# A change to a kernel

A Trainium2 kernel in raw Bass. Each change is traced through the code before it is run; then its result is given, and at the end why.

## The inputs

From the reference program:

~~~python
D_MODEL = 1024
BATCH = 1
SEQ = 256
DEPTH = 2
N_A_LAYERS = DEPTH // 2
N_B_LAYERS = DEPTH - N_A_LAYERS
A_HEADS = 16
A_HEAD_DIM = D_MODEL // A_HEADS
MOBA_BLOCK = 256
MOBA_TOPK = 3
MOBA_QCHUNK = 64
B_HEADS = 8
B_HEAD_DIM = D_MODEL // (2 * B_HEADS)
B_QBLOCK = 128
D_FF = 128 * (-(-8 * D_MODEL // (3 * 128)))
CONV_WIDTH = 3
ROPE_THETA = 500000.0
ROPE_FRACTION = 4
LN_EPS = 1e-5
SUBLN_EPS = 1e-5
DEEPNORM_ALPHA = (2 * DEPTH) ** 0.25
DEEPNORM_BETA = (8 * DEPTH) ** -0.25
kernel_name = "yoco_moba_diffattn_convffn_deepnorm"
_drawn_inputs = setup_inputs
def setup_inputs(seed: int = 0) -> dict:
    key = jax.random.key(seed)
    ks = jax.random.split(key, 16)
    D = D_MODEL
    f32 = jnp.float32
    nrm = lambda k, shape, s: jax.random.normal(k, shape, f32) * s
    x = jax.random.normal(ks[0], (BATCH, SEQ, D), f32)
    offsets = jax.random.randint(ks[1], (BATCH, 1), 0, 1024, dtype=jnp.int32)
    positions = offsets + jnp.arange(SEQ, dtype=jnp.int32)[None, :]
    qkv_scale = jnp.concatenate([jnp.ones((2 * D,), f32), jnp.full((D,), DEEPNORM_BETA, f32)])
    a_w_qkv = nrm(ks[2], (N_A_LAYERS, D, 3 * D), D ** -0.5) * qkv_scale
    a_w_o = nrm(ks[3], (N_A_LAYERS, D, D), D ** -0.5 * DEEPNORM_BETA)
    kv_scale = jnp.concatenate([jnp.ones((D,), f32), jnp.full((D,), DEEPNORM_BETA, f32)])
    w_kv_shared = nrm(ks[4], (D, 2 * D), D ** -0.5) * kv_scale
    b_w_q = nrm(ks[5], (N_B_LAYERS, D, D), D ** -0.5)
    b_w_o = nrm(ks[6], (N_B_LAYERS, D, D), D ** -0.5 * DEEPNORM_BETA)
    b_lambda = nrm(ks[7], (N_B_LAYERS, 4, B_HEAD_DIM), 0.1)
    b_subln_g = 1.0 + nrm(ks[8], (N_B_LAYERS, 2 * B_HEAD_DIM), 0.02)
    ln_g = 1.0 + nrm(ks[9], (DEPTH, 2, D), 0.02)
    ln_b = nrm(ks[10], (DEPTH, 2, D), 0.02)
    ffn_w_in = nrm(ks[11], (DEPTH, D, 2 * D_FF), D ** -0.5)
    ffn_conv_w = nrm(ks[12], (DEPTH, CONV_WIDTH, D_FF), CONV_WIDTH ** -0.5)
    ffn_conv_b = nrm(ks[13], (DEPTH, D_FF), 0.01)
    ffn_w_out = nrm(ks[14], (DEPTH, D_FF, D), D_FF ** -0.5 * DEEPNORM_BETA)
    return {"x": x, "positions": positions, "a_w_qkv": a_w_qkv, "a_w_o": a_w_o,
            "w_kv_shared": w_kv_shared, "b_w_q": b_w_q, "b_w_o": b_w_o,
            "b_lambda": b_lambda, "b_subln_g": b_subln_g, "ln_g": ln_g, "ln_b": ln_b,
            "ffn_w_in": ffn_w_in, "ffn_conv_w": ffn_conv_w, "ffn_conv_b": ffn_conv_b,
            "ffn_w_out": ffn_w_out}
def setup_inputs(seed=0):
    import zlib
    import numpy as np
    out = dict(_drawn_inputs(seed))
    spreads = {}
    factors = {'b_subln_g': 23.923, 'ffn_conv_b': 8.0}
    for name, (base, spread) in spreads.items():
        noise = np.random.default_rng([zlib.crc32(name.encode()), seed]).standard_normal(out[name].shape)
        drawn = base * np.exp(spread * noise) if base else spread * noise
        out[name] = __import__('jax').numpy.asarray(drawn.astype(out[name].dtype))
    for name, factor in factors.items():
        out[name] = (out[name] * factor).astype(out[name].dtype)
    return out
~~~

## The kernel

This version passes the check below. Parts that the changes do not touch are left out, as marked.

~~~python
import math
from contextlib import ExitStack
import concourse.bass as bass
import numpy as np
from concourse import mybir
F32 = mybir.dt.float32
F32R = mybir.dt.float32r
I32 = mybir.dt.int32
ALU = mybir.AluOpType
ACT = mybir.ActivationFunctionType
AX = mybir.AxisListType
P = 128
RAW_RING = 3
RING = 4
CHUNK = 2048
FIRST = 3
PIECES = 4
WARM_UP = (6, 2, 2)
X_ORDER = (0, 2, 1, 3)
BATCH, MOVED = 4, 12
HIDDEN = 4
MOVE_AHEAD = 6
COLUMNS = ((0, 0), (1, 0), (0, 1), (1, 1), (2, 0), (2, 1))
MASKED = -1e30
SUM_EPS = 1e-5
ROPE_THETA = 500000.0
TWO_PI = 2.0 * math.pi
ROUND = 1.5 * 2.0 ** 23
def two_pi_pieces():
    rest, pieces = TWO_PI, []
    for _ in range(3):
        e = math.floor(math.log2(rest)) - 11
        piece = math.floor(rest / 2.0 ** e) * 2.0 ** e
        pieces.append(piece)
        rest -= piece
    return pieces
STEPS = {
# ... lines 38 to 63 left out
PV_GROUPS = ((0, 1, 2, 3), (4, 5, 6, 7), (8, 9, 10, 11), (12, 13), (14, 15))
PAIR_GROUP = [n for n, heads in enumerate(PV_GROUPS) for _ in heads[::2]]
LAG = {"move": 3.0, "prob_move": 3.0}
TURN_FILLS = ("probT", "outT")
LANDING, FIRST_LANDING = (6.2, 5.6), {3: 9.5, 4: 12.5, 5: 15.5}
HOP = (0.57, 0.11)
PATIENCE = (
# ... lines 71 to 75 left out
TAKES = (
# ... lines 77 to 82 left out
def column(mat, g):
    return COLUMNS.index((mat, g))
def rank(cg):
    return sum(mat < 2 for mat, _ in COLUMNS[:cg])
def mixer_schedule(layer, first_chunk):
    A = layer == 0
    after = {}
    def add(step, *needs):
        after[step] = [n for n in needs if n in after]
# ... lines 92 to 111 left out
        for half in range(2):
# ... lines 113 to 126 left out
        for st in range(2):
# ... lines 128 to 138 left out
    for half in range(2):
# ... lines 140 to 178 left out
    for kt in range(8):
        for st in range(2):
# ... lines 181 to 233 left out
        engine, takes = STEPS[step[0]]
# ... lines 235 to 246 left out
        elif step[0] in ("qkT_out", "probT_out") or not A and step[0] == "out_lo":
            turn_bank_free = end[step]
    return order
def yoco_trunk(nc, x, positions, a_w_qkv, a_w_o, w_kv_shared, b_w_q, b_w_o, b_lambda, b_subln_g,
               ln_g, ln_b, ffn_w_in, ffn_conv_w, ffn_conv_b, ffn_w_out, out):
    SEQ, D = x.shape[1], x.shape[2]
    LAYERS = ln_g.shape[0]
    DFF = ffn_w_out.shape[1]
    ST, KT = SEQ // P, D // P
    FT = DFF // P
    GROUPS = FT // 2
    HALF = D // 2
    ALPHA = (2 * LAYERS) ** 0.25
    SCALE = 64 ** -0.5
    LAMBDA_INIT = 0.8 - 0.6 * math.exp(-0.3 * (LAYERS // 2))
    ROT = 8
    assert (SEQ, D, LAYERS, FT % 2) == (256, 1024, 2, 0)
    QKV_CHUNKS, WO_CHUNKS = 12, 4
    LAYER_CHUNKS = QKV_CHUNKS + WO_CHUNKS + 3 * GROUPS
    CHUNKS = LAYERS * LAYER_CHUNKS
    MAPS = 16
    POOL_SPLITS = {}
    for layer in range(LAYERS):
# ... lines 270 to 274 left out
    POOL_PARTS = [part for n in range(2 * LAYERS) for st in range(ST) for parts in POOL_SPLITS.get((n, st), ([], [])) for part in parts]
    POOL_CHUNKS = sorted({c for c, _ in POOL_PARTS})
    SHARED = LAYER_CHUNKS + 1
    BY_HALVES = [QKV_CHUNKS + WO_CHUNKS + 1, LAYER_CHUNKS, SHARED, LAYER_CHUNKS + QKV_CHUNKS + WO_CHUNKS + 1]
    def pool_count(c, half):
        return POOL_PARTS.index((c, half)) + 1
    def by_vector(c):
        return (c, 1) not in POOL_PARTS
# ... lines 283 to 286 left out
    def second_behind(i):
        if i == GROUPS - 1:
            return [GROUPS - 4, GROUPS - 3]
        return [i - 3] if i >= 3 else []
# ... lines 291 to 294 left out
    def ffn_chunk(layer, i, which):
        return layer * LAYER_CHUNKS + QKV_CHUNKS + WO_CHUNKS + ffn_order.index((i, which))
    IN_CHUNKS = {ffn_chunk(layer, i, h) for layer in range(LAYERS) for i in range(GROUPS) for h in range(2)}
    def raw_count(c):
        return sum(32 if n in IN_CHUNKS else 16 for n in range(c % RAW_RING, c + 1, RAW_RING))
    ffn_moves_ahead = {}
    for layer in range(LAYERS):
# ... lines 302 to 304 left out
    for layer in range(LAYERS):
# ... lines 306 to 313 left out
    def turned_column(layer, n):
        return [c for c in COLUMNS if c[0] < 2][n % 4], layer + n // 4
    def x_position(n, f):
        return X_ORDER.index(f) if n == 0 else f
    def pairs_of(n):
        return slice(PV_GROUPS[n][0] // 2, PV_GROUPS[n][-1] // 2 + 1)
    def pair_cols(n):
        pairs = len(PV_GROUPS[n]) // 2
        return out_bank[:, 0:pairs * SEQ].rearrange("p (k q) -> p k q", k=pairs)
    def proj_bank(cg, st):
        return wide[2 + st] if cg == 1 else wide[st]
    with ExitStack() as ctx:
        def sb(name, shape, dt=F32):
            return ctx.enter_context(nc.sbuf_tensor(name, shape, dt))
        def sem(name):
            return ctx.enter_context(nc.semaphore(name))
# ... lines 330 to 332 left out
        xs = sb("xs", [P, ST, D])
        xT = sb("xT", [P, 2, KT, SEQ], F32R)
        xT_hi, xT_lo = xT[:, 0, :, :], xT[:, 1, :, :]
# ... lines 336 to 374 left out
        minus_half = sb("minus_half", [P, ST])
        ident = sb("ident", [P, P])
        causal = [sb(f"causal{layer}", [P, 3 * P]) for layer in range(LAYERS)]
        pos_i = sb("pos_i", [P, ST], I32)
# ... lines 379 to 392 left out
        lam_exp = sb("lam_exp", [P, 2])
        neg_lam = sb("neg_lam", [P, 1])
        neg_lam_r = sb("neg_lam_r", [P, 2, ST])
        eps_sq = sb("eps_sq", [P, 4, ST])
        sub_g = sb("sub_g", [P, 1])
        sub_gain = sb("sub_gain", [P, 1])
        def bank(name):
            return ctx.enter_context(nc.psum_tensor(name, [P, 512], F32))
        wide = [bank(f"wide{b}") for b in range(4)]
        score_bank = [bank("score0"), bank("score1")]
        turn_bank = bank("turn")
        out_bank = bank("outb")
        side = [score_bank[0], score_bank[1], turn_bank, out_bank]
        in_banks = [side[0:2], side[2:4]]
        score_banks = score_bank + wide[2:4]
        raw_in = [sem(f"raw_in{s}") for s in range(RAW_RING)]
        hi_done, lo_done, chunk_used = sem("hi_done"), sem("lo_done"), sem("chunk_used")
        x_in = [sem(f"x_in{f}") for f in range(2 * ST)]
        pos_in, small_in, norm_in, out_stored = sem("pos_in"), sem("small_in"), sem("norm_in"), sem("out_stored")
        consts_done = sem("consts_done")
        angle_done, sines_done, lam_dot_done, lam_exp_done = (
            sem("angle_done"), sem("sines_done"), sem("lam_dot_done"), sem("lam_exp_done"))
        pool_step, dve_step = sem("pool_step"), sem("dve_step")
        xT_filled, xhi_done, xlo_done = sem("xT_filled"), sem("xhi_done"), sem("xlo_done")
        cols_filled, cols_drained = sem("cols_filled"), sem("cols_drained")
        first_half_done, proj_drained, rope_done = sem("first_half_done"), sem("proj_drained"), sem("rope_done")
        turn_filled, turn_drained, turned_done = sem("turn_filled"), sem("turn_drained"), sem("turned_done")
        prob_turned, prob_moved = sem("prob_turned"), [sem(f"prob_moved{n}") for n in range(2)]
        moved = {(mat, g): sem(f"moved_{'qk'[mat]}{g}") for mat in range(2) for g in range(2)}
        scores_done, max_done, exp_done, norm_done = (
            sem("scores_done"), sem("max_done"), sem("exp_done"), sem("norm_done"))
        pv_done, squares_done, eps_done, mean_sq_done, rms_done, head_done = (
            sem("pv_done"), sem("squares_done"), sem("eps_done"), sem("mean_sq_done"), sem("rms_done"), sem("head_done"))
        ohi_done, olo_done = sem("ohi_done"), sem("olo_done")
        y_done, var_done, std_done, norm_x_done = sem("y_done"), sem("var_done"), sem("std_done"), sem("norm_x_done")
        in_rows_done, in_turned, in_carried = sem("in_rows_done"), sem("in_turned"), sem("in_carried")
        stats_done, head_rows_done, zeros_done = sem("stats_done"), sem("head_rows_done"), sem("zeros_done")
        gained_done, scaled_done = sem("gained_done"), sem("scaled_done")
        first_in = [sem(f"first_in{c}") for c in range(FIRST)]
        piece_in = [sem(f"piece_in{q}") for q in range(PIECES - 1)]
        hi_pieces, lo_pieces, pool_lo_done = sem("hi_pieces"), sem("lo_pieces"), sem("pool_lo_done")
        tap_done, conv_done, gelu_done, hidden_done = sem("tap_done"), sem("conv_done"), sem("gelu_done"), sem("hidden_done")
        hhi_done, hlo_done = sem("hhi_done"), sem("hlo_done")
        half_hi_done, shared_lo_done = sem("half_hi_done"), sem("shared_lo_done")
        def carried(part):
            return in_moved.rearrange("p a (j s t) -> p j s a t", j=4, s=ST)[:, part]
        def by_quarters(tile):
            return tile.rearrange("p (s a t) -> p s a t", s=ST, a=4)
        block = ctx.enter_context(nc.Block())
        @block.sync
        def _(sp):
            def load_x(f):
                st, half = divmod(f, 2)
                cols = slice(half * HALF, (half + 1) * HALF)
                sp.dma_start(xs[:, st, cols], x[0, st * P:(st + 1) * P, cols]).then_inc(x_in[f], 16)
            def load_small():
                sp.dma_start(lam_in[:, :, :], bass.AP(tensor=b_lambda.tensor, offset=b_lambda.offset,
                                                          ap=[[0, P], [64, 4], [1, 64]])
                               ).then_inc(small_in, 16)
                sp.dma_start(sub_g[:, :], b_subln_g[0].rearrange("(p o) -> p o", o=1)).then_inc(small_in, 16)
                for layer in range(LAYERS):
                    sp.dma_start(conv_rows[0:3 * FT, layer, :],
                                   ffn_conv_w[layer].rearrange("t (j p) -> (t j) p", p=P)).then_inc(small_in, 16)
                    sp.dma_start(conv_rows[3 * FT:4 * FT, layer, :],
                                   ffn_conv_b[layer].rearrange("(j p) -> j p", p=P)).then_inc(small_in, 16)
            load_x(0)
            def move(layer, cg):
                mat, g = COLUMNS[cg]
                sp.wait_ge(turned_done, 4 * layer + rank(cg) + 1)
                for a in range(4):
                    into = headT[1][:, 4 * g + a, :] if mat else headT[0][:, 4 * g:4 * g + 4, 64 * a:64 * a + 64]
                    sp.dma_start(into,
                                 turned[32 * a:32 * a + 32, rank(cg) % 2, :, :]).then_inc(moved[mat, g], 16)
            def prob_move(n):
                sp.wait_ge(prob_turned, BATCH * (n + 1))
                if n == 1:
                    sp.wait_ge(prob_moved[0], 64)
                elif n == 2:
                    sp.wait_ge(pv_done, BATCH)
                for a in range(4):
                    part = slice(a * BATCH * 3 * 32, (a + 1) * BATCH * 3 * 32)
                    sp.dma_start(probsT_A[n % 2][:, part],
                                 prob_stage[n][32 * a:32 * a + 32].rearrange("p b s k q -> p b (s k q)")
                                 ).then_inc(prob_moved[n % 2], 16)
            def in_move(layer, i):
                t = GROUPS * layer + i
                sp.wait_ge(in_turned, ST * t + ST)
                for a in range(4):
                    sp.dma_start(in_moved[:, a, :], turned[32 * a:32 * a + 32, t % 2, :, :]).then_inc(in_carried, 16)
            def load(c, *parts):
# ... lines 483 to 495 left out
                slot = c % RAW_RING
                for into, src in parts:
                    sp.dma_start(into(raw[slot][:, :]), src).then_inc(raw_in[slot], 16)
            for layer in range(LAYERS):
                base = layer * LAYER_CHUNKS
# ... lines 501 to 532 left out
                def load_in(i):
                    for h in range(2):
                        load(ffn_chunk(layer, i, h),
                             *[(lambda r, w=w: r.rearrange("p (k w n) -> p k w n", k=4, w=2)[:, :, w, :],
                                w_in[:, 4 * h:4 * h + 4, w * DFF + i * 2 * P:w * DFF + (i + 1) * 2 * P]) for w in range(2)])
                def load_out(i):
                    load(ffn_chunk(layer, i, 2), (lambda r: r.rearrange("p (k n) -> p k n", k=2), w_out[:, 2 * i:2 * i + 2, :]))
# ... lines 540 to 548 left out
            for st in range(ST):
                for half in range(2):
                    cols = slice(half * HALF, (half + 1) * HALF)
                    sp.wait_ge(norm_x_done, 4 * (2 * LAYERS - 1) + 2 * st + half + 1)
                    sp.dma_start(out[0, st * P:(st + 1) * P, cols], xs[:, st, cols]).then_inc(out_stored, 16)
            sp.wait_ge(out_stored, 16 * 2 * ST)
        @block.gpsimd
        def _(pool):
            nc.gpsimd.memset(ident[:, :], 0.0).then_inc(pool_step, 1)
            pool.wait_ge(pool_step, 1)
            nc.gpsimd.affine_select(ident[:, :], ident[:, :], pattern=[[-1, P]], compare_op=ALU.not_equal,
# ... lines 560 to 564 left out
            def pool_link(ins):
                n_links[0] += 1
                ins.then_inc(pool_step, 1)
                pool.wait_ge(pool_step, n_links[0])
# ... lines 569 to 603 left out
            def pool_split_lo(c, half):
                if half == 0 and c in BY_HALVES:
                    pool.wait_ge(half_hi_done, BY_HALVES.index(c) + 1)
                else:
                    pool.wait_ge(hi_done, c + 1)
                part = slice(half * CHUNK // 2, (half + 1) * CHUNK // 2)
                nc.gpsimd.tensor_tensor(w_lo[c % RING][:, part], raw[c % RAW_RING][:, part],
                                        w_hi[c % RING][:, part].bitcast(F32), ALU.subtract).then_inc(pool_lo_done, 1)
            def load_norm(n):
                if n:
                    pool.wait_ge(norm_x_done, 4 * n)
                for tile, src in ((gain, ln_g), (shift, ln_b)):
                    pool.dma_start(tile[:, :], bass.AP(tensor=src.tensor, offset=src.offset + n * D,
                                                       ap=[[0, P], [1, D]])).then_inc(norm_in, 16)
            for n in range(2 * LAYERS):
# ... lines 619 to 631 left out
                for st in range(ST):
# ... lines 633 to 640 left out
                    if (n, st) == (2 * LAYERS - 1, 0):
                        for half in range(2):
                            cols = slice(half * HALF, (half + 1) * HALF)
                            pool.wait_ge(scaled_done, half + 1)
                            nc.gpsimd.tensor_tensor(xs[:, 0, cols], xs[:, 0, cols], shift[:, cols],
                                                    ALU.add).then_inc(norm_x_done, 1)
                    for c, half in after:
                        pool.wait_ge(norm_x_done, 4 * n + 2 * st + 2)
                        pool_split_lo(c, half)
        @block.scalar
        def _(act):
            for st in range(ST):
                act.dma_start(pos_i[:, st:st + 1], positions[0, st * P:(st + 1) * P].rearrange("(p o) -> p o", o=1)
                              ).then_inc(pos_in, 16)
            def split_hi(c, half=None):
                if c >= CHUNKS:
                    return
                part = slice(0, CHUNK) if half is None else slice(half * CHUNK // 2, (half + 1) * CHUNK // 2)
                act.wait_ge(raw_in[c % RAW_RING], raw_count(c))
                if c >= RING:
                    act.wait_ge(chunk_used, c - RING + 1)
                ins = nc.scalar.activation(w_hi[c % RING][:, part], raw[c % RAW_RING][:, part], ACT.Copy)
                if half != 0:
                    ins.then_inc(hi_done, 1)
                elif c in BY_HALVES:
                    ins.then_inc(half_hi_done, 1)
            def xT_hi_part(n, fills=range(4)):
                for f in fills:
                    act.wait_ge(xT_filled, 4 * n + x_position(n, f) + 1)
                    st, half = divmod(f, 2)
                    nc.scalar.activation(xT_hi[:, 4 * half:4 * half + 4, st * P:(st + 1) * P],
                                         side[f][:, :].rearrange("p (k q) -> p k q", k=4),
                                         ACT.Copy).then_inc(xhi_done, 1)
            def first_piece(c, q):
                if c == 0:
                    act.wait_ge(piece_in[q] if q < PIECES - 1 else raw_in[c], 16)
                else:
                    act.wait_ge(first_in[c] if q < PIECES // 2 else raw_in[c], 16)
                part = slice(q * CHUNK // PIECES, (q + 1) * CHUNK // PIECES)
                nc.scalar.activation(w_hi[c][:, part], raw[c][:, part], ACT.Copy).then_inc(
                    hi_pieces if q < PIECES - 1 else hi_done, 1)
            for c in range(FIRST):
                for q in range(PIECES):
                    if c == 0 and q < 2:
                        xT_hi_part(0, X_ORDER[q:q + 1])
                    elif c == 1 and q == 0:
                        xT_hi_part(0, X_ORDER[2:4])
                    first_piece(c, q)
            act.wait_ge(angle_done, 1)
            nc.scalar.activation(sines[:, 0], angle[:, :, :], ACT.Sin)
            nc.scalar.activation(sines[:, 1], angle[:, :, :], ACT.Sin, scale=0.5).then_inc(sines_done, 1)
            for layer in range(LAYERS):
                base = layer * LAYER_CHUNKS
                for kind, m, *rest in schedule[layer]["ACT"]:
                    if kind == "split_hi":
                        split_hi(m, rest[0])
                    elif kind == "drain":
# ... lines 698 to 703 left out
                        dst = rows[mat][:, st, :] if mat < 2 else v_rows[:, st, g * HALF:(g + 1) * HALF]
                        nc.scalar.activation(dst, proj_bank(m, st)[:, :], ACT.Copy).then_inc(proj_drained, 1)
                    elif kind == "exp":
                        if layer == 0 and m == 0:
                            act.wait_ge(cols_filled, 1)
                            for n in range(LAYERS):
                                last = nc.scalar.activation(conv_cols[:, n, :], out_bank[:, 4 * FT * n:4 * FT * (n + 1)],
                                                            ACT.Copy)
                            last.then_inc(cols_drained, 1)
                        if layer == 1 and m == 0:
# ... lines 714 to 720 left out
                        elif layer == 1:
                            act.wait_ge(turn_filled, fill_of[(1, "probT", m // 2 - 2)] + 1)
                        for q, (lo, hi) in enumerate(((0, P), (P, 3 * P))):
                            last = nc.scalar.activation(probs[:, m % 4, lo:hi], masked[:, m % 2, lo:hi], ACT.Exp,
                                                        scale=-1.0, bias=neg_max[:, m % 4, q:q + 1],
                                                        accum_out=sums[:, m % 4, q:q + 1])
                        last.then_inc(exp_done, 1)
                    elif kind == "probT_out":
                        act.wait_ge(turn_filled, fill_of[(layer, "probT", m)] + 1)
                        act.wait_ge(pv_done, MAPS + m - 1 if layer else 2 * BATCH)
                        into = probsT[:, m % 2, :] if layer else spare[:, m % BATCH * 3 * P:(m % BATCH + 1) * 3 * P]
                        nc.scalar.activation(into, turn_bank[:, 0:3 * P], ACT.Copy).then_inc(turn_drained, 1)
                    elif kind == "pv_out":
                        act.wait_ge(pv_done, MAPS + m + 1)
                        if m >= 2:
                            act.wait_ge(head_done, m - 1)
                        nc.scalar.activation(head_rows[:, m % 2, :], out_bank[:, 0:SEQ],
                                             ACT.Copy).then_inc(head_rows_done, 1)
                    elif kind == "square":
                        act.wait_ge(head_rows_done, m + 1)
# ... lines 741 to 744 left out
                    elif kind == "out_hi" and layer == 0:
                        act.wait_ge(pv_done, PV_GROUPS[m][-1] + 1)
                        nc.scalar.activation(oT_hi[:, pairs_of(m), :], pair_cols(m), ACT.Copy).then_inc(ohi_done, 1)
                    elif kind == "out_hi":
                        act.wait_ge(turn_filled, fill_of[(1, "outT", m)] + 1)
                        nc.scalar.activation(oT_hi[:, m, :], turn_bank[:, 0:SEQ], ACT.Copy,
                                             scale=sub_gain[:, 0:1]).then_inc(ohi_done, 1)
                c = base + QKV_CHUNKS + WO_CHUNKS
# ... lines 753 to 756 left out
                def taps(i):
                    t = GROUPS * layer + i
                    act.wait_ge(in_carried, 64 * (t + 1))
                    for tt in range(2):
                        if t > 0:
                            act.wait_ge(conv_done, 2 * t + tt - 1)
                        nc.scalar.activation(by_quarters(up[:, tt, :]), carried(tt), ACT.Copy)
                        nc.scalar.activation(by_quarters(conv[:, tt, :]), carried(tt), ACT.Identity,
                                             scale=conv_cols[:, layer, 2 * FT + 2 * i + tt:2 * FT + 2 * i + tt + 1],
                                             bias=conv_cols[:, layer, 3 * FT + 2 * i + tt:3 * FT + 2 * i + tt + 1]
                                             ).then_inc(tap_done, 1)
                def make_gelu(i):
                    t = GROUPS * layer + i
                    for tt in range(2):
                        act.wait_ge(conv_done, 2 * t + tt + 1)
                        if t > 0:
                            act.wait_ge(hidden_done, 2 * t + tt - 1)
                        nc.scalar.activation(gelu[:, tt, :], conv[:, tt, :], ACT.Gelu_apprx_tanh).then_inc(gelu_done, 1)
                def make_h_hi(i):
                    for tt in range(2):
                        act.wait_ge(hidden_done, 2 * (GROUPS * layer + i) + tt + 1)
                        if tt == 0 and i >= HIDDEN:
                            act.wait_ge(chunk_used, ffn_chunk(layer, i - HIDDEN, 2) + 1)
                        nc.scalar.activation(hT_hi[i % HIDDEN][:, tt, :], hidden[:, tt, :], ACT.Copy).then_inc(hhi_done, 1)
                for i in range(GROUPS):
                    split_hi(ffn_chunk(layer, i, 0) + RING)
# ... lines 783 to 803 left out
                else:
                    act.wait_ge(gained_done, 1)
                    act.wait_ge(std_done, ST * (2 * LAYERS - 1) + 1)
                    for half in range(2):
                        cols = slice(half * HALF, (half + 1) * HALF)
                        nc.scalar.activation(xs[:, 0, cols], xs[:, 0, cols], ACT.Copy,
                                             scale=std_inv[:, 0:1]).then_inc(scaled_done, 1)
        @block.vector
        def _(dve):
            steps = {"n": 0}
            def link(ins):
                steps["n"] += 1
                ins.then_inc(dve_step, 1)
                dve.wait_ge(dve_step, steps["n"])
            def split_lo(c, half=None):
                if c >= CHUNKS or not by_vector(c):
                    return
                part = slice(0, CHUNK) if half is None else slice(half * CHUNK // 2, (half + 1) * CHUNK // 2)
                if half == 0 and c in BY_HALVES:
                    dve.wait_ge(half_hi_done, BY_HALVES.index(c) + 1)
                else:
                    dve.wait_ge(hi_done, c + 1)
                count = 1
                if c in POOL_CHUNKS and half == 1:
                    dve.wait_ge(pool_lo_done, pool_count(c, 0))
                if not by_vector(c - 1):
                    dve.wait_ge(pool_lo_done, pool_count(c - 1, 1))
                    count = 2 if by_vector(c - 2) else 3
                ins = nc.vector.tensor_tensor(w_lo[c % RING][:, part], raw[c % RAW_RING][:, part],
                                              w_hi[c % RING][:, part].bitcast(F32), ALU.subtract)
                if half != 0:
                    ins.then_inc(lo_done, count)
            def split_shared_lo():
                part = slice(0, CHUNK // 2)
                dve.wait_ge(half_hi_done, BY_HALVES.index(SHARED) + 1)
                nc.vector.tensor_tensor(w_lo[SHARED % RING][:, part], raw[SHARED % RAW_RING][:, part],
                                        w_hi[SHARED % RING][:, part].bitcast(F32), ALU.subtract).then_inc(shared_lo_done, 1)
            def xT_lo_part(n, fills):
                for f in fills:
                    dve.wait_ge(xhi_done, 4 * n + x_position(n, f) + 1)
                    st, half = divmod(f, 2)
                    part = (slice(None), slice(4 * half, 4 * half + 4), slice(st * P, (st + 1) * P))
                    nc.vector.tensor_tensor(xT_lo[part], side[f][:, :].rearrange("p (k q) -> p k q", k=4),
                                            xT_hi[part].bitcast(F32), ALU.subtract).then_inc(xlo_done, 1)
            def residual(n, st, half):
                add_residual(n, st, half)
                statistics(st, half)
            def statistics(st, half):
                nc.vector.bn_stats(stats[:, st, half, :], xs[:, st, half * HALF:(half + 1) * HALF]).then_inc(stats_done, 1)
            def add_residual(n, st, half):
                part = xs[:, st, half * HALF:(half + 1) * HALF]
                if (st, half) == (1, 1):
                    dve.wait_ge(chunk_used, (n // 2) * LAYER_CHUNKS + (QKV_CHUNKS + WO_CHUNKS if n % 2 == 0
                                                                       else LAYER_CHUNKS))
                else:
                    dve.wait_ge(y_done, 3 * n + 2 * st + half + 1)
                link(nc.vector.scalar_tensor_tensor(part, part, ALPHA, wide[2 * st + half][:, :], ALU.mult, ALU.add))
            def layer_norm(n, st):
                dve.wait_ge(stats_done, 4 * n + 2 * st + 2)
                link(nc.vector.bn_aggr(moments[:, st, :], stats[:, st, :, :].rearrange("p a b -> p (a b)")))
                nc.vector.tensor_scalar(var_eps[:, st:st + 1], moments[:, st, 1:2], SUM_EPS, None,
                                        ALU.add).then_inc(var_done, 1)
                if st == 0:
                    dve.wait_ge(norm_in, 32 * (n + 1))
                for half in range(2):
                    cols = slice(half * HALF, (half + 1) * HALF)
                    last = nc.vector.scalar_tensor_tensor(xs[:, st, cols], xs[:, st, cols], moments[:, st, 0:1],
                                                          gain[:, cols], ALU.subtract, ALU.mult)
                if (n, st) == (2 * LAYERS - 1, 0):
                    last.then_inc(gained_done, 1)
# ... lines 874 to 876 left out
                for half in range(2):
                    cols = slice(half * HALF, (half + 1) * HALF)
                    nc.vector.scalar_tensor_tensor(xs[:, st, cols], xs[:, st, cols], std_inv[:, st:st + 1],
                                                   shift[:, cols], ALU.mult, ALU.add).then_inc(norm_x_done, 1)
            nc.vector.memset(zeros[:, :].bitcast(F32), 0.0).then_inc(zeros_done, 1)
            def first_piece(c, q):
                dve.wait_ge(*((hi_pieces, (PIECES - 1) * c + q + 1) if q < PIECES - 1 else (hi_done, c + 1)))
                part = slice(q * CHUNK // PIECES, (q + 1) * CHUNK // PIECES)
                nc.vector.tensor_tensor(w_lo[c][:, part], raw[c][:, part], w_hi[c][:, part].bitcast(F32),
                                        ALU.subtract).then_inc(lo_pieces if q < PIECES - 1 else lo_done, 1)
            for c in range(FIRST):
                for q in range(PIECES):
# ... lines 889 to 901 left out
            for layer in range(LAYERS):
                base = layer * LAYER_CHUNKS
                for kind, m, *rest in schedule[layer]["DVE"]:
# ... lines 905 to 911 left out
                            def over_heads(table, a, b):
                                return table[:, st, a:b].unsqueeze(1).broadcast_to([P, KT, b - a])
# ... lines 914 to 1005 left out
                    elif kind == "out_lo":
                        dve.wait_ge(ohi_done, len(PV_GROUPS) * layer + m + 1)
                        if layer == 0:
                            nc.vector.tensor_tensor(oT_lo[:, pairs_of(m), :], pair_cols(m), oT_hi[:, pairs_of(m), :].bitcast(F32),
                                                    ALU.subtract).then_inc(olo_done, 1)
                        else:
                            nc.vector.scalar_tensor_tensor(oT_lo[:, m, :], turn_bank[:, 0:SEQ], sub_gain[:, 0:1],
                                                           oT_hi[:, m, :].bitcast(F32), ALU.mult,
                                                           ALU.subtract).then_inc(turn_drained, 1)
                n, c = 2 * layer, base + QKV_CHUNKS + WO_CHUNKS
                residual(n, 0, 0)
# ... lines 1017 to 1027 left out
                def turn_in(i, st):
                    t = GROUPS * layer + i
                    dve.wait_ge(*((in_rows_done, t + 1) if st == 0 else (chunk_used, ffn_chunk(layer, i, 1) + 1)))
                    if st == 0 and t >= 2:
                        dve.wait_ge(in_carried, 64 * (t - 1))
                    bank = (wide[0:2] if i == 0 else in_banks[(i - 1) % 2])[st]
                    into = turned[:, t % 2, :, :].rearrange("p b (j s t) -> p b j s t", j=4, s=ST)
                    nc.vector.transpose(into[:, :, :, st, :], bank[:, :].rearrange("p (j f b) -> p b j f", j=4, b=4)
                                        ).then_inc(in_turned, 1)
                def make_hidden(i, tt):
                    t = GROUPS * layer + i
                    dve.wait_ge(gelu_done, 2 * t + tt + 1)
                    if t > 0:
                        dve.wait_ge(hhi_done, 2 * t + tt - 1)
                    nc.vector.tensor_tensor(by_quarters(hidden[:, tt, :]), by_quarters(gelu[:, tt, :]), carried(2 + tt),
                                            ALU.mult).then_inc(hidden_done, 1)
                def make_h_lo(i, tt):
                    dve.wait_ge(hhi_done, 2 * (GROUPS * layer + i) + tt + 1)
                    nc.vector.tensor_tensor(hT_lo[i % HIDDEN][:, tt, :], hidden[:, tt, :],
                                            hT_hi[i % HIDDEN][:, tt, :].bitcast(F32), ALU.subtract).then_inc(hlo_done, 1)
                def add_taps(i):
                    for tt in range(2):
                        dve.wait_ge(tap_done, 2 * (GROUPS * layer + i) + tt + 1)
                        link(nc.vector.scalar_tensor_tensor(conv[:, tt, 1:SEQ], up[:, tt, 0:SEQ - 1],
                                                            conv_cols[:, layer, FT + 2 * i + tt:FT + 2 * i + tt + 1],
                                                            conv[:, tt, 1:SEQ], ALU.mult, ALU.add))
                        nc.vector.scalar_tensor_tensor(conv[:, tt, 2:SEQ], up[:, tt, 0:SEQ - 2],
                                                       conv_cols[:, layer, 2 * i + tt:2 * i + tt + 1],
                                                       conv[:, tt, 2:SEQ], ALU.mult, ALU.add).then_inc(conv_done, 1)
# ... lines 1057 to 1096 left out
                statistics(1, 0)
                if layer + 1 < LAYERS:
                    xT_lo_part(n + 1, (1,))
                residual(n, 1, 1)
                layer_norm(n, 1)
                if layer + 1 < LAYERS:
                    split_lo(c + 2, 1)
                    xT_lo_part(n + 1, (2, 3))
                    split_lo(c + 3)
        @block.tensor
        def _(pe):
            def product(dst, a_hi, a_lo, b_hi, b_lo, start, stop):
                nc.tensor.matmul(dst, a_hi, b_hi, start=start, stop=False, skip_group_check=True)
                nc.tensor.matmul(dst, a_hi, b_lo, start=False, stop=False, skip_group_check=True)
                return nc.tensor.matmul(dst, a_lo, b_hi, start=False, stop=stop, skip_group_check=True)
            def x_transposes(n, fills=range(4)):
                for f in fills:
                    st, half = divmod(f, 2)
                    if n == 0:
                        pe.wait_ge(x_in[f], 16)
                        pe.wait_ge(consts_done, 1)
                    else:
                        pe.wait_ge(norm_x_done, 4 * (n - 1) + f + 1)
                    for k in range(4):
                        last = nc.tensor.transpose(side[f][:, k * P:(k + 1) * P],
                                                   xs[:, st, (4 * half + k) * P:(4 * half + k + 1) * P], ident[:, :])
                    last.then_inc(xT_filled, 1)
            pe.wait_ge(zeros_done, 1)
            for n, products in enumerate(WARM_UP):
                for _ in range(products):
                    nc.tensor.matmul(wide[3][:, :], zeros[:, 0:P], zeros[:, :], start=True, stop=True)
                if n < 2:
                    x_transposes(0, X_ORDER[n:n + 1])
            for layer in range(LAYERS):
                base = layer * LAYER_CHUNKS
                for kind, m, *rest in schedule[layer]["PE"]:
                    j = MAPS * layer + m
                    if kind == "proj":
                        cg, (kt, st) = m, rest
                        c = base + 2 * cg + kt // 4
                        if layer and (cg, kt, st) in ((0, 0, 0), (1, 0, 0)):
                            x_transposes(2 * layer, (1,) if cg == 0 else (2, 3))
                        if layer == 0 and (cg, kt, st) == (0, 2, 1):
                            x_transposes(0, X_ORDER[2:4])
                        if cg == 0 and kt % 4 == 0:
                            pe.wait_ge(xlo_done, 8 * layer + x_position(2 * layer, 2 * st + kt // 4) + 1)
                        if c < FIRST and kt % 4 < PIECES - 1:
                            pe.wait_ge(lo_pieces, (PIECES - 1) * c + kt % 4 + 1)
                        elif c == SHARED and kt % 4 == 0:
                            pe.wait_ge(shared_lo_done, 1)
# ... lines 1147 to 1154 left out
                        if kt == 0 and cg >= 2:
                            pe.wait_ge(proj_drained, 12 * layer + 2 * (cg - 1 if cg > 2 else 0) + st + 1)
                        cols = slice((kt % 4) * HALF, (kt % 4 + 1) * HALF)
                        rs = slice(st * P, (st + 1) * P)
                        last = product(proj_bank(cg, st)[:, :], xT_hi[:, kt, rs], xT_lo[:, kt, rs],
                                       w_hi[c % RING][:, cols], w_lo[c % RING][:, cols], kt == 0, kt == KT - 1)
                        if kt % 4 == 3 and st == 1:
# ... lines 1162 to 1164 left out
                    elif kind == "scores":
# ... lines 1166 to 1168 left out
                        if layer == 0 and m == 0:
                            pe.wait_ge(small_in, 16 * 6)
                            for n in range(LAYERS):
                                last = nc.tensor.transpose(out_bank[:, 4 * FT * n:4 * FT * (n + 1)], conv_rows[:, n, :],
                                                           ident[0:4 * FT, 0:4 * FT])
                            last.then_inc(cols_filled, 1)
                        if layer or m:
                            pe.wait_ge(max_done, MAPS * layer + 4 * m)
                        def heads_of(r, tile):
                            kT = headT[1][r, 4 * g:4 * g + 4, :].rearrange("p a (t c) -> p t a c", t=4)[:, tile % 4]
                            if layer == 0 and 2 * tile < MOVED:
                                kT = kT.rearrange("p a (n i) -> p n a i", i=8)
                                kT = [kT[:, 0:4], kT]
                            else:
                                kT = kT.rearrange("p a (s q) -> p s a q", s=ST)
                                kT = [kT[:, 0], kT]
                            return headT[0][r, tile, :].rearrange("p (n s) -> p s n", s=ST), kT
                        heads = [(slice(64 * (h % 2), 64 * (h % 2) + 64), 2 * m + h // 2, score_banks[h]) for h in range(4)]
                        for two in (heads[0:2], heads[2:4]):
                            for r, tile, scores in two:
                                qT, kT = heads_of(r, tile)
                                nc.tensor.matmul(scores[:, 0:P], qT[:, 0, :], kT[0], start=True, stop=True)
                            for r, tile, scores in two:
                                qT, kT = heads_of(r, tile)
                                nc.tensor.matmul(scores[:, P:3 * P], qT[:, 1, :], kT[1], start=True,
                                                 stop=True).then_inc(scores_done, 1)
                    elif kind == "probT":
# ... lines 1196 to 1199 left out
                        for b in range(3):
                            last = nc.tensor.transpose(turn_bank[:, b * P:(b + 1) * P], probs[:, slot, b * P:(b + 1) * P],
                                                       ident[:, :])
                        last.then_inc(turn_filled, 1)
                    elif kind == "pv":
# ... lines 1205 to 1213 left out
                        if layer == 0:
# ... lines 1215 to 1220 left out
                            else:
                                turned_probs = spare[:, :].rearrange("p (s k q) -> p s k q", s=BATCH, k=3)
                            for n, head in enumerate(PV_GROUPS[m][::2]):
                                part = [out_bank[0:64, n * SEQ:(n + 1) * SEQ], out_bank[64:P, n * SEQ:(n + 1) * SEQ]]
                                for h in range(2):
                                    col = 64 * (head + h)
                                    nc.tensor.matmul(part[h][:, 0:SEQ], v_rows[:, 0, col:col + 64],
                                                     turned_probs[:, (head + h) % 4, 0:2], start=n == 0, stop=False,
                                                     skip_group_check=True)
                                for h in range(2):
                                    col = 64 * (head + h)
                                    nc.tensor.matmul(part[h][:, P:SEQ], v_rows[:, 1, col:col + 64],
                                                     turned_probs[:, (head + h) % 4, 2], start=False, stop=True,
                                                     skip_group_check=True).then_inc(pv_done, 1)
                        else:
# ... lines 1236 to 1240 left out
                            v = [v_rows[:, st, P * m:P * (m + 1)] for st in range(ST)]
                            nc.tensor.matmul(out_bank[:, 0:P], pT[:, 0:P], v[0], start=True, stop=True)
                            nc.tensor.matmul(out_bank[:, P:SEQ], pT[:, P:SEQ], v[0], start=True, stop=False)
                            nc.tensor.matmul(out_bank[:, P:SEQ], pT[:, SEQ:3 * P], v[1], start=False,
                                             stop=True).then_inc(pv_done, 1)
                    elif kind == "outT":
                        pe.wait_ge(head_done, m + 1)
                        pe.wait_ge(turn_drained, fill_of[(1, "outT", m)])
                        for st in range(ST):
                            last = nc.tensor.transpose(turn_bank[:, st * P:(st + 1) * P], head_out[:, st, :], ident[:, :])
                        last.then_inc(turn_filled, 1)
                    elif kind == "wo":
# ... lines 1253 to 1263 left out
                        if kt == 0:
                            pe.wait_ge(*((proj_drained, 12 * layer + 11 + half) if st == 0 else (max_done, MAPS * (layer + 1))))
                        rs = slice(st * P, (st + 1) * P)
                        cols = slice((2 * (kt % 2) + half) * HALF, (2 * (kt % 2) + half + 1) * HALF)
                        last = product(wide[2 * st + half][:, :], oT_hi[:, kt, rs], oT_lo[:, kt, rs],
                                       w_hi[c % RING][:, cols], w_lo[c % RING][:, cols], kt == 0, kt == KT - 1)
                        if st == 1 and half == 1 and kt % 2 == 1:
                            last.then_inc(chunk_used, 1)
                        elif kt == KT - 1:
                            last.then_inc(y_done, 1)
                def in_product(i):
                    t = GROUPS * layer + i
                    chunks = [ffn_chunk(layer, i, h) for h in range(2)]
                    banks = wide[0:2] if i == 0 else in_banks[(i - 1) % 2]
                    if i >= 3:
                        pe.wait_ge(in_turned, ST * (t - 2) + ST)
                    for h, st in ((0, 0), (1, 0), (0, 1), (1, 1)) if i == 0 else ((0, 0), (0, 1), (1, 0), (1, 1)):
                        c = chunks[h]
                        for k in range(4):
                            kt = 4 * h + k
                            if st == 0 and k % 2 == 0 and (c, k // 2) in POOL_PARTS:
                                pe.wait_ge(pool_lo_done, pool_count(c, k // 2))
                            elif st == 0 and k == 0:
                                pe.wait_ge(lo_done, c + 1)
                            if i == 0 and (kt, st) in ((7, 0), (0, 1)):
                                x_transposes(2 * layer + 1, (2 + st,))
                            if i == 0 and k == 0:
                                pe.wait_ge(xlo_done, 8 * layer + 4 + 2 * st + h + 1)
                            rs = slice(st * P, (st + 1) * P)
                            cols = slice(k * HALF, (k + 1) * HALF)
                            last = product(banks[st][:, :], xT_hi[:, kt, rs], xT_lo[:, kt, rs],
                                           w_hi[c % RING][:, cols], w_lo[c % RING][:, cols], kt == 0, kt == KT - 1)
                        if st == 1:
                            last.then_inc(chunk_used, 1)
                        elif h == 1:
                            last.then_inc(in_rows_done, 1)
                def out_product(i, st, half):
                    if (st, half) == (0, 0):
                        if i == 0:
                            pe.wait_ge(in_turned, ST * GROUPS * layer + ST)
                        pe.wait_ge(lo_done, ffn_chunk(layer, i, 2) + 1)
                        pe.wait_ge(hlo_done, 2 * (GROUPS * layer + i) + 2)
                    rs = slice(st * P, (st + 1) * P)
                    slot, b = ffn_chunk(layer, i, 2) % RING, i % HIDDEN
                    for tt in range(2):
                        cols = slice((2 * tt + half) * HALF, (2 * tt + half + 1) * HALF)
                        last = product(wide[2 * st + half][:, :], hT_hi[b][:, tt, rs], hT_lo[b][:, tt, rs],
                                       w_hi[slot][:, cols], w_lo[slot][:, cols], i == 0 and tt == 0, i == GROUPS - 1 and tt == 1)
                    return last
                for i in range(GROUPS):
                    in_product(i)
# ... lines 1315 to 1331 left out
_INS = ["x", "positions", "a_w_qkv", "a_w_o", "w_kv_shared", "b_w_q", "b_w_o", "b_lambda", "b_subln_g", "ln_g",
        "ln_b", "ffn_w_in", "ffn_conv_w", "ffn_conv_b", "ffn_w_out"]
def kernel(**inputs):
# ... lines 1335 to 1338 left out
    for name in _INS:
        a = np.ascontiguousarray(inputs[name])
        arrays[f"in_{name}"] = a
        args.append(nc.dram_tensor(f"in_{name}", a.shape, mybir.dt.from_np(a.dtype), kind="ExternalInput").ap())
    shape = inputs["x"].shape
    args.append(nc.dram_tensor("out_0", shape, F32, kind="ExternalOutput").ap())
# ... lines 1345 to 1348 left out
~~~

## The check

Each version is built for the chip and then run in the instruction-level simulator with its race detector on. The run must end, and the outputs must be finite and agree with the reference within bounds. A version can fail by a data race, a semaphore race, a deadlock, NaN or inf, wrong values, a read of memory that it has not written, or a refusal by the build. The simulator fills memory that was never written with NaN and refuses most reads of bytes that still belong to an earlier tile. The race detector takes semaphore waits and drains, with what follows from them, as order. Queue order serves between TensorE's matmuls and transposes, except in the row-tile case below; on another engine it does not order a compute instruction's write after an earlier compute instruction's read, whatever the distance. It also counts as data races, when nothing orders them, two engines on one PSUM bank and 32-partition quadrant, reads included; two matmuls from different row tiles of one tiling mode into one bank and quadrant; and two Pool instructions in which different Q7 cores both read or both write the same 16 partitions, the cores being counted from each operand's start partition. A wait on an engine's compute instruction covers its earlier compute instructions. Most reads of SBUF or PSUM bytes last written under another tensor's name are refused, padding included.

## Change 1, to the kernel above

~~~diff
--- before.py
+++ after.py
@@ -414,6 +414,7 @@
             sem("angle_done"), sem("sines_done"), sem("lam_dot_done"), sem("lam_exp_done"))
         pool_step, dve_step = sem("pool_step"), sem("dve_step")
         xT_filled, xhi_done, xlo_done = sem("xT_filled"), sem("xhi_done"), sem("xlo_done")
+        x_pair_hi_done, x_pair_lo_done = sem("x_pair_hi_done"), sem("x_pair_lo_done")
         cols_filled, cols_drained = sem("cols_filled"), sem("cols_drained")
         first_half_done, proj_drained, rope_done = sem("first_half_done"), sem("proj_drained"), sem("rope_done")
         turn_filled, turn_drained, turned_done = sem("turn_filled"), sem("turn_drained"), sem("turned_done")
@@ -668,6 +669,12 @@
                 for f in fills:
                     act.wait_ge(xT_filled, 4 * n + x_position(n, f) + 1)
                     st, half = divmod(f, 2)
+                    if n % 2 and f == 2:
+                        nc.scalar.activation(xT_hi[:, 0:2, P:2 * P], side[f][:, 0:2 * P].rearrange("p (k q) -> p k q", k=2),
+                                             ACT.Copy).then_inc(x_pair_hi_done, 1)
+                        nc.scalar.activation(xT_hi[:, 2:4, P:2 * P], side[f][:, 2 * P:4 * P].rearrange("p (k q) -> p k q", k=2),
+                                             ACT.Copy).then_inc(xhi_done, 1)
+                        continue
                     nc.scalar.activation(xT_hi[:, 4 * half:4 * half + 4, st * P:(st + 1) * P],
                                          side[f][:, :].rearrange("p (k q) -> p k q", k=4),
                                          ACT.Copy).then_inc(xhi_done, 1)
@@ -840,6 +847,14 @@
                                         w_hi[SHARED % RING][:, part].bitcast(F32), ALU.subtract).then_inc(shared_lo_done, 1)
             def xT_lo_part(n, fills):
                 for f in fills:
+                    if n % 2 and f == 2:
+                        for pair, lo_done_now in enumerate((x_pair_lo_done, xlo_done)):
+                            tiles = slice(2 * pair, 2 * pair + 2)
+                            dve.wait_ge(*((x_pair_hi_done, n // 2 + 1) if pair == 0 else (xhi_done, 4 * n + 3)))
+                            nc.vector.tensor_tensor(xT_lo[:, tiles, P:2 * P],
+                                                    side[f][:, 2 * P * pair:2 * P * (pair + 1)].rearrange("p (k q) -> p k q", k=2),
+                                                    xT_hi[:, tiles, P:2 * P].bitcast(F32), ALU.subtract).then_inc(lo_done_now, 1)
+                        continue
                     dve.wait_ge(xhi_done, 4 * n + x_position(n, f) + 1)
                     st, half = divmod(f, 2)
                     part = (slice(None), slice(4 * half, 4 * half + 4), slice(st * P, (st + 1) * P))
@@ -1287,7 +1302,9 @@
                                 pe.wait_ge(lo_done, c + 1)
                             if i == 0 and (kt, st) in ((7, 0), (0, 1)):
                                 x_transposes(2 * layer + 1, (2 + st,))
-                            if i == 0 and k == 0:
+                            if i == 0 and (kt, st) == (0, 1):
+                                pe.wait_ge(x_pair_lo_done, layer + 1)
+                            elif i == 0 and k == (2 if (h, st) == (0, 1) else 0):
                                 pe.wait_ge(xlo_done, 8 * layer + 4 + 2 * st + h + 1)
                             rs = slice(st * P, (st + 1) * P)
                             cols = slice(k * HALF, (k + 1) * HALF)
~~~

### Trace

1. The diff, hunk by hunk.
- Hunk 1 adds the semaphores `x_pair_hi_done` and `x_pair_lo_done`.
- Hunk 2, ScalarE `xT_hi_part`: for odd `n` and `f == 2` the copy out of `side[2]` becomes two copies. Columns 0:256 go to `xT_hi[:, 0:2, P:2P]` and increment `x_pair_hi_done`. Columns 256:512 go to `xT_hi[:, 2:4, P:2P]` and increment `xhi_done`.
- Hunk 3, VectorE `xT_lo_part`: the same case becomes two subtractions. Pair 0 waits on `x_pair_hi_done`, reads `side[2][:, 0:256]` and increments `x_pair_lo_done`. Pair 1 waits on `xhi_done`, reads `side[2][:, 256:512]` and increments `xlo_done`.
- Hunk 4, TensorE `in_product`: at `i == 0`, `(kt, st) == (0, 1)` it waits on `x_pair_lo_done`, and the `xlo_done` wait of `(h, st) == (0, 1)` moves from `k == 0` to `k == 2`.

2. When is the new branch taken? `n % 2` is true for n = 1 and n = 3. TensorE fills these through `x_transposes(2 * layer + 1, (2 + st,))`: at `(kt, st) == (7, 0)` f = 2, at `(0, 1)` f = 3. The fill of f = 2 writes `side[f][:, k * P:(k + 1) * P]` for k = 0..3. The calls `xT_hi_part(1, ...)` and `xT_lo_part(1, ...)` are in left-out lines. The printed TensorE wait `xlo_done >= 8 * layer + 4 + 2 * st + h + 1` counts 5, 6, 7, 8 for layer 0, so one increment comes per f of n = 1, and f = 2 is the seventh.

3. What is `side[2]`? `side = [score_bank[0], score_bank[1], turn_bank, out_bank]`, so it is `turn_bank`, made by `nc.psum_tensor(name, [P, 512], F32)`. That is 512 × 4 = 2048 bytes per partition, one bank of 2 KiB. Columns 0:256 are bytes 0..1023 and columns 256:512 are bytes 1024..2047 of that same bank. Both slices take `[:, ...]`, all 128 partitions, so all four quadrants.

4. Shapes. Source `side[f][:, 0:2 * P]` rearranged with k = 2 is [128, 2, 128], and `xT_hi[:, 0:2, P:2 * P]` is [128, 2, 128]. For f = 2, `divmod(2, 2)` gives st = 1, half = 0, so the old target was `xT_hi[:, 0:4, 128:256]`; the two new targets cover it exactly. On VectorE each subtraction has one PSUM input and one SBUF input, float32 through the `bitcast`, which the one-PSUM-input limit allows. Operands are legal.

5. Counts.
- `xhi_done` still gains one per f. For n = 1: n = 0 gave 4, f = 0 and 1 give 5 and 6, and the second copy of f = 2 gives 7 = `4 * n + 3`. For n = 3 it gives 15.
- `x_pair_hi_done` reaches 1 at n = 1 and 2 at n = 3; the waits are `n // 2 + 1` = 1 and 2.
- `x_pair_lo_done` reaches 1 and 2; TensorE waits for `layer + 1` = 1 and 2.
- `xlo_done` reaches 7 on pair 1; TensorE waits at h = 0, st = 1, k = 2 for 0 + 4 + 2 + 0 + 1 = 7, and 15 in layer 1.
Each new semaphore has one incrementing engine and one increment per layer, so every wait has a single increment that meets it.

6. Can a wait stall for ever? TensorE order for i = 0 is (h, st) = (0,0), (1,0), (0,1), (1,1). The f = 2 transposes are issued at kt = 7, st = 0 and increment `xT_filled` to 7. The new wait on `x_pair_lo_done` comes later in the queue, after the f = 3 transposes. ScalarE's first copy needs `xT_filled >= 4 + 2 + 1 = 7`, VectorE pair 0 needs that copy, and the increments sit where the old ones sat. The new wait is met earlier than the old wait for 7 was, so no cycle is added.

7. TensorE reads of SBUF at st = 1, h = 0.
- kt = 0, 1 read `xT_hi[:, kt, 128:256]` and `xT_lo[:, kt, 128:256]`. The wait on `x_pair_lo_done` covers pair 0, which wrote `xT_lo[:, 0:2]` after waiting on the copy that wrote `xT_hi[:, 0:2]`.
- kt = 2, 3 follow `xlo_done >= 7`, which covers pair 1 and, through `xhi_done >= 7`, the second copy.
- h = 1, st = 1: the condition is `k == 0`, wait for 8, unchanged. For (0,0) and (1,0) the waits stay at k = 0 for 5 and 6.
All four tiles are written before their first read.

8. Later TensorE writes of `turn_bank`. `in_banks[1] = side[2:4]` is the target of `in_product(2)`, since `(2 - 1) % 2 = 1`. By then TensorE has passed `xlo_done >= 7` and 8, which follow both VectorE reads and, by way of `xhi_done`, both ScalarE reads. That reuse is ordered.

9. Is ScalarE's second copy ordered against VectorE's pair 0? The sequence for n = 1, f = 2:
- ScalarE: `act.wait_ge(xT_filled, 7)`, copy A reads bytes 0..1023, increments `x_pair_hi_done` to 1; copy B reads bytes 1024..2047, increments `xhi_done` to 7. No wait stands between A and B.
- VectorE: `dve.wait_ge(x_pair_hi_done, 1)`, then pair 0 reads bytes 0..1023 of `turn_bank`.
The wait on A covers ScalarE's earlier instructions, not B. The highest `xhi_done` value VectorE has waited on in this function before is 6, for f = 1. The wait for 7 comes only before pair 1. So B is not ordered before pair 0. In the other direction, B waits on nothing that pair 0 increments; `x_pair_lo_done` is waited on by TensorE alone. An indirect order through left-out waits would make the new wait on `x_pair_hi_done` idle, and the printed lines give none. In the old code `dve.wait_ge(xhi_done, 4 * n + x_position(n, f) + 1)` placed the whole ScalarE read of the bank before the VectorE read; for pair 0 that wait is gone.

10. Do disjoint columns excuse the overlap? The check counts two engines on one PSUM bank and quadrant as a race, reads included. The Trainium skill, page "PSUM — Partial Sum Buffer", states that a ScalarE read with a VectorE read in one bank and quadrant collides even at disjoint columns, and that guarding must go by bank and quadrant, not by address. B and pair 0 are such a pair, on all four quadrants, with no semaphore between them.

11. Remaining neighbours. A and B write disjoint parts of `xT_hi`. Pair 0 reads `xT_hi[:, 0:2]` while B writes `xT_hi[:, 2:4]`, different SBUF bytes. Pair 1 follows `xhi_done >= 7`, so it is clear of both copies.

12. Weighing. Shapes, counts and SBUF ordering close in steps 4 to 8, and no deadlock arises. The fault of steps 9 and 10 is a missing order, present on every schedule, first met at the start of layer 0's feed-forward part (n = 1) and again at n = 3. The forecast is a data race: ScalarE's second copy and VectorE's pair 0 on `turn_bank`.

Verdict before the run: it fails with a data race (chance of passing: 3 in 100).

### Result

The version failed with a data race.

~~~text
PsumBankConflict: PSUM bank conflict (core 0): DVE READ(turn) and the earlier Activation READ(turn) both use PSUM bank 6, partitions 0-31, and nothing orders them: the earlier instruction is Activation instruction #110 and engine DVE is only synchronized with Activation instructions through #109.
Prior Instruction I-890 : ACT Activation out=[dt.float32r@xT_set+640:[[4096, 128], [256, 2], [1, 128]]] in=[dt.float32@turn_set+256:[[512, 128], [1, 256]], 0, 1, 0] func=ActivationFunctionType.Copy  update:S[xhi_done]++1
Current Instruction I-2165 : DVE TensorTensor wait:S[x_pair_hi_done]>=1 out=[dt.float32r@xT_set+2176:[[4096, 128], [256, 2], [1, 128]]] in=[dt.float32@turn_set:[[512, 128], [1, 256]], dt.float32@xT_set+128:[[4096, 128], [256, 2], [1, 128]]] op=AluOpType.subtract  update:S[x_pair_lo_done]++1
~~~

## Trying a fix

Steps 9 and 10 found it: Activation #110, I-890, is copy B of `turn`; DVE I-2165 is pair 0, whose `x_pair_hi_done` wait reaches only #109. Pair 0 must wait for `xhi_done`; holding B behind pair 0 instead would make ScalarE wait on VectorE's queue.

~~~diff
--- before.py
+++ after.py
@@ -851,5 +851,5 @@
                         for pair, lo_done_now in enumerate((x_pair_lo_done, xlo_done)):
                             tiles = slice(2 * pair, 2 * pair + 2)
-                            dve.wait_ge(*((x_pair_hi_done, n // 2 + 1) if pair == 0 else (xhi_done, 4 * n + 3)))
+                            dve.wait_ge(xhi_done, 4 * n + 3)
                             nc.vector.tensor_tensor(xT_lo[:, tiles, P:2 * P],
                                                     side[f][:, 2 * P * pair:2 * P * (pair + 1)].rearrange("p (k q) -> p k q", k=2),
~~~

Both subtractions now follow `xhi_done` at 7 and 15, so both ScalarE reads of `turn_bank` precede them, and the wait covers the first copy's write too. TensorE keeps its earlier start on `x_pair_lo_done`. `x_pair_hi_done` is left without a waiter, which races with nothing. The wait for 7 stood there before the change, so no cycle arises. The remaining risk is an order in left-out lines that the moved TensorE wait used to supply; the printed bank reuses do not need it. Chance of passing: 93 in 100.

The patched version passed the check.

The pass confirms that `dve.wait_ge(xhi_done, 4 * n + 3)` closes the fault in the simulator; the patched version was not run on a chip. The patch cures it, and TensorE's start on `x_pair_lo_done` stays. It gives up pair 0's overlap with ScalarE's second copy. The two-part copy remains, but nothing waits on `x_pair_hi_done`. Holding the second copy until `x_pair_lo_done` was not tried.

## Why change 1 failed

The check, and the Trainium skill's page "PSUM — Partial Sum Buffer", guard PSUM by bank and quadrant: two engines collide there even when both only read, and at disjoint columns. Before the change, `dve.wait_ge(xhi_done, ...)` put the single whole-bank copy before VectorE's read.

A chip would be harmed whenever the two reads overlap: the page reports a collision error and mostly wrong read data (not run).

The trace in hindsight. Steps 9 and 10 decided the case and hold, with step 3 supplying the single bank. The values 7 and 15 for `xhi_done` and `xlo_done`, and 1 and 2 for the new semaphores, recount correctly. Steps 2, 6 and 9 rested in part on the left-out calls of `xT_hi_part(1, ...)` and `xT_lo_part(1, ...)`. The message settles the doubt of step 9: no left-out wait orders the second copy before pair 0. Its `x_pair_hi_done` count of 1 fits n = 1 as the first occurrence. That run stopped there. The patched version ran to the end with TensorE's moved waits unchanged, which bears out the closures of steps 7 and 8, and no second fault showed.

To carry over. When a PSUM evacuation is split so that a second engine starts after the first piece, check whether the pieces share a bank and quadrant. If they do, the two engines' accesses need an order between them, for example by letting the second engine wait for the last piece, or the pieces must sit in different banks or quadrants; disjoint columns do not separate them.
